# A change to a kernel

A Trainium2 kernel in raw Bass. Each change is traced through the code before it is run; then its result is given, and at the end why.

## The inputs

From the reference program:

~~~python
D_MODEL = 1024
BATCH = 1
SEQ = 256
DEPTH = 1
HEAD_DIM = 64
MIX_WIDTH = D_MODEL
RWKV_WIDTH = MIX_WIDTH // 2
MOBA_WIDTH = MIX_WIDTH - RWKV_WIDTH
RWKV_HEADS = RWKV_WIDTH // HEAD_DIM
MOBA_HEADS = MOBA_WIDTH // HEAD_DIM
DECAY_LORA = max(32, int(round(1.8 * D_MODEL ** 0.5 / 32)) * 32)
AAA_LORA = max(32, int(round(1.8 * D_MODEL ** 0.5 / 32)) * 32)
GATE_LORA = max(32, int(round(0.6 * D_MODEL ** 0.8 / 32)) * 32)
RWKV_LN_EPS = 64e-5
RWKV_PROJ = 3 * RWKV_WIDTH + DECAY_LORA + AAA_LORA + GATE_LORA
MOBA_PROJ = 3 * MOBA_WIDTH
IN_COLS = RWKV_PROJ + MOBA_PROJ
MOBA_BLOCK = 256
MOBA_TOPK = 3
MOBA_QUERY_CHUNK = 16
N_EXPERTS = 32
TOP_K = 4
D_FF = D_MODEL
SWIGLU_LIMIT = 7.0
SWIGLU_ALPHA = 1.702
EXPERT_ROWS = 128
NORM_EPS = 1e-6
N_MIXERS = 2
N_MEM = 256
MEM_HEADS = 4
MEM_HD = 64
SB_HEADS = 12
SB_HD = 64
SB_BLOCK = 128
HG_HEADS = 6
HG_DK = 128
HG_DV = 128
HG_CHUNK = 64
D_FF_2 = 4 * D_MODEL
D_MIX = SB_HEADS * SB_HD + MEM_HEADS * MEM_HD
LN_EPS = 1e-5
def setup_inputs(seed=0):
    out = dict(first_inputs(seed))
    for name, value in second_inputs(seed + 1).items():
        if name != "x":
            out[name + "_2"] = value
    return out
def setup_inputs(seed=0):
    import zlib
    import numpy as np
    out = dict(_drawn_inputs(seed))
    spreads = {}
    factors = {'norm1_g': 3.438,
     'rwkv_w_up': 8.0,
     'rwkv_k_k': 25.269,
     'rwkv_k_a': 3.539,
     'rwkv_ln_g': 18.589,
     'rwkv_ln_b': 45.591,
     'q_norm_g': 8.0,
     'k_norm_g': 8.0,
     'b_router': 30.878,
     'b_gate_up': 62.231,
     'b_down': 64.0,
     'ln_ffn_b_2': 2.782,
     'norm2_g': 4.894}
    for name, (base, spread) in spreads.items():
        noise = np.random.default_rng([zlib.crc32(name.encode()), seed]).standard_normal(out[name].shape)
        drawn = base * np.exp(spread * noise) if base else spread * noise
        out[name] = __import__('jax').numpy.asarray(drawn.astype(out[name].dtype))
    for name, factor in factors.items():
        out[name] = (out[name] * factor).astype(out[name].dtype)
    return out
~~~

## The kernel

This version passes the check below. Parts that the changes do not touch are left out, as marked.

~~~python
from contextlib import ExitStack
import math
import numpy as np
import concourse.bass as bass
from concourse import mybir
F32 = mybir.dt.float32
I32 = mybir.dt.int32
ALU = mybir.AluOpType
ACT = mybir.ActivationFunctionType
AX = mybir.AxisListType
P = 128
D = 1024
T = 256
KT = D // P
# ... lines 15 to 19 left out
LORA = 2 * LOW + GLOW
E_N = 32
FF = 1024
# ... lines 23 to 45 left out
N_ROWS = _r
# ... lines 47 to 68 left out
    def add(self, ins):
        self.n += 1
        ins.then_inc(self.sem, 1)
    def wait(self):
        self.eng.wait_ge(self.sem, self.n)
    def link(self, ins):
        self.add(ins)
        self.wait()
def build(nc, a, out):
    ctx = ExitStack()
    with ctx:
        def sb(name, shape, dt=F32):
            return ctx.enter_context(nc.sbuf_tensor(name, shape, dt))
        sems = {}
        def S(name):
            if name not in sems:
                sems[name] = ctx.enter_context(nc.semaphore(name))
            return sems[name]
# ... lines 87 to 92 left out
        def at(name):
            e = next(e for e in MILESTONES if name in MILESTONES[e])
            return S(f"{e}_milestones"), MILESTONES[e].index(name) + 1
        ring = sb("ring", [P, RING, SLOT])
        ident = sb("ident", [P, P])
# ... lines 98 to 112 left out
        par = sb("par", [P, N_ROWS + N_ROWS2])
# ... lines 114 to 116 left out
        mods = sb("mods", [P, 48])
        sc1 = sb("sc1", [P, KT])
        sc2 = sb("sc2", [P, KT])
# ... lines 120 to 141 left out
        hT = sb("hT", [P, KT, T])
        tok = sb("tok", [P, TT, D])
        yT = sb("yT", [P, KT, T])
        work = sb("work", [P, 6560])
        psum = ctx.enter_context(nc.psum_tensor("psum", [P, 8, 512], F32))
        def B(i):
            return psum[:, i, :]
        ws = ring[:, PRO_RING:RING, :].rearrange("p a b -> p (a b)")
        def view(base, off, shape):
            n = int(np.prod(shape))
            v = base[:, off:off + n]
            if len(shape) == 1:
                return v
            names = "abcd"[:len(shape)]
            kw = {names[i]: shape[i] for i in range(len(shape))}
            return v.rearrange(f"p ({' '.join(names)}) -> p {' '.join(names)}", **kw)
        hT_f = hT[:, :, :].rearrange("p a b -> p (a b)")
        tok_f = tok[:, :, :].rearrange("p a b -> p (a b)")
        work_f = work[:, :]
# ... lines 161 to 175 left out
        praw = [view(work_f, 0, [4, T + 1]), view(work_f, 1028, [4, T + 1])]
        qk = view(work_f, 2056, [8, T])
        vm = view(work_f, 4104, [TT, RW])
        s0 = view(work_f, 5128, [RT, HD])
        bonus = view(work_f, 5384, [RT, T])
        atr = view(work_f, 0, [4, 2 * P])
        ktr = view(work_f, 1028, [4, 2 * P])
        sc_p = view(hT_f, 0, [2, 3 * P])
        pt_p = view(hT_f, 768, [2, 3 * P])
        x_inv, xt_inv, y_inv = view(tok_f, 0, [4, P]), view(tok_f, 512, [4, P]), view(tok_f, 1024, [4, P])
        bt = [view(tok_f, 1536, [4, P]), view(hT_f, 1536, [4, P])]
        rr, w1, w2, uu = (view(ws, 9984 + 256 * i, [4, HD]) for i in range(4))
        prow = view(ws, 0, [P])
# ... lines 189 to 196 stand in the diff
        ended = yT[0:1, 2:8, :].rearrange("p a b -> p (a b)").rearrange("p (g e) -> p g e", g=N_ITEM)
        x_tm = yT[:, 0:2, :].rearrange("p a b -> p (a b)")
        ye = view(work_f, 3584, [512])
        sel = view(work_f, 4096, [TT, CAP])
        selw = view(work_f, 4224, [TT, 2, CAP])
        selT = view(work_f, 4480, [T])
        gt = view(work_f, 4736, [512])
        ut = view(work_f, 5248, [512])
        sgm = view(work_f, 5760, [512])
        one_e = view(work_f, 6272, [CAP])
        bgu = view(hT_f, 0, [512])
        mem_tok = view(hT_f, 0, [TT, D])
# ... lines 209 to 227 left out
        def chunk_cols(w, c0, n):
            return w[:, c0:c0 + n].rearrange("(k p) n -> p k n", p=P)
        W_IN = [(1536, LORA), (512, 512), (0, 512), (1024, 512), (1824, 512), (2336, 512), (2848, 512)]
        def pro_slot(n):
            return (n + 2) % PRO_RING
        def slot8(s, n=512):
            return ring[:, s, 0:KT * n].rearrange("p (k n) -> p k n", k=KT)
# ... lines 235 to 244 left out
        def _(sp_):
            def load(dst, src, sem):
                nc.sync.dma_start(dst, src).then_inc(sem, 16)
            for n in range(N_PRO):
# ... lines 249 to 265 stand in the diff
                    return a["w_gate_up"][0, e, 512 * h:512 * (h + 1), :].rearrange(
                        "(p c) n -> p c n", c=4)[:, c0:c0 + 2, :]
                return a["w_down"][0, e, 512 * (j - 4):512 * (j - 3), :].rearrange("(p c) n -> p c n", c=4)
            def moe_src_dyn(e, j):
                if j < 4:
                    h, c0 = j // 2, 2 * (j % 2)
                    return a["w_gate_up"][0, bass.ds(e, 1), 512 * h:512 * (h + 1), :].rearrange(
                        "o (p c) n -> p (o c) n", c=4)[:, c0:c0 + 2, :]
# ... lines 274 to 278 left out
            sp_.wait_ge(S("work_space_free"), 1)
            for m in range(RING):
                if m >= PRO_RING:
                    sp_.wait_ge(S("halves_used"), 2 * (N_PRO - PRO_RING + (m - PRO_RING) + 1))
                load(moe_dst(m), moe_src(m // CHUNKS_E, m % CHUNKS_E), S(f"moe_in{moe_slot(m)}"))
            sp_.wait_ge(*at("npass_ready"))
            def freed(j, g):
                if j < 4:
                    sp_.wait_ge(S("e_gu"), g * 5 + [1, 2, 3, 5][j])
                else:
                    sp_.wait_ge(S("e_down"), g * 2 + (j - 3))
# ... lines 290 to 309 left out
            for n in range(N_POST):
# ... lines 311 to 315 left out
                elif n < 9:
                    sp_.wait_ge(S("lin_done"), [2, 5, 6, 8, 10][n - 4])
                elif n < 11:
                    sp_.wait_ge(S("mix_done"), n - 6)
                elif n < 19:
                    sp_.wait_ge(S("up_done"), 2 * (n - 10))
                else:
                    sp_.wait_ge(S("down_used"), 2 * (n - 18))
                if n < 5:
                    c = 0
                    for c0, w in W_SB[n]:
                        load(slot8(s)[:, :, c:c + w], chunk_cols(a["w_in_sb_2"][0], c0, w), S(f"post_in{s}"))
                        c += w
                elif n < 7:
                    load(slot8(s), chunk_cols(a["w_out_2"][0], 512 * (n - 5), 512), S(f"post_in{s}"))
                elif n < 15:
                    load(slot8(s), chunk_cols(a["w_up_2"][0], 512 * (n - 7), 512), S(f"post_in{s}"))
                else:
                    r0 = 512 * (n - 15)
                    load(ring[:, s, :].rearrange("p (k n) -> p k n", k=4),
                         a["w_down_2"][0, r0:r0 + 512, :].rearrange("(k p) n -> p k n", p=P), S(f"post_in{s}"))
            for i in range(TT):
                for h in range(2):
                    sp_.wait_ge(S("out_ready"), 2 * i + h + 1)
                    nc.sync.dma_start(out[0, i * P:(i + 1) * P, 512 * h:512 * (h + 1)],
                                      tok[:, i, 512 * h:512 * (h + 1)]).then_inc(S("out_stored"), 16)
            sp_.wait_ge(S("out_stored"), 16 * 4)
        @block.gpsimd
        def _(g):
            ch = Chain(g, S("pool_chain"))
# ... lines 346 to 352 stand in the diff
            ch.link(g_.memset(pos_tri[:, :], 1.0))
            ch.link(g_.memset(lvl[:, :, :], 0.0))
            ch.link(g_.memset(lvl0n[:, :], 0.0))
            ch.link(g_.memset(mask_b[:, 0:P], 1.0))
            ch.link(g_.memset(mask_b[:, P:2 * P], -1.0))
            ch.link(g_.memset(mask_k[:, :], 1.0))
# ... lines 359 to 371 stand in the diff
            ch.link(g_.memset(blk[HD:P, HD:P], 1.0))
            select(rev_tri[:, :], [[-1, P]], 0, 1, ALU.is_ge)
            select(pos_tri[:, :], [[1, P]], 0, -1, ALU.is_gt)
            for m in (mask_b, mask_k):
                select(m[:, 0:P], [[1, P]], 0, -1, ALU.is_gt)
                select(m[:, P:2 * P], [[1, P]], 0, -1, ALU.is_ge)
            select(neg_tri[:, :], [[-1, P]], 0, 1, ALU.is_ge)
            select(sb_neg[:, 0:T], [[1, T]], 0, -1, ALU.is_gt, BIG)
            select(sb_neg[:, T:3 * P], [[1, P]], 0, -1, ALU.is_gt, BIG)
            ch.link(g_.iota(iota[:, :], pattern=[[1, T]], base=0, channel_multiplier=0,
                           allow_small_or_imprecise_dtypes=True))
            ch.link(g_.iota(alibi[:, 0:P], pattern=[[1, P]], base=0, channel_multiplier=-1,
                           allow_small_or_imprecise_dtypes=True))
            ch.link(g_.iota(alibi[:, P:3 * P], pattern=[[1, T]], base=-P, channel_multiplier=-1,
                           allow_small_or_imprecise_dtypes=True))
            for n, b in enumerate(LEVELS):
                v = lvl[:, n, :].rearrange("p (j x) -> p j x", x=2 * b)[:, :, b:2 * b]
                ch.link(g_.memset(v, -1.0 if n == 0 else 1.0))
            ch.link(g_.memset(lvl0n[:, :].rearrange("p (j x) -> p j x", x=2)[:, :, 0:1], -1.0))
# ... lines 391 to 399 left out
            for n, b in enumerate(LEVELS):
                v = lvl[:, n, :].rearrange("p (j x) -> p j x", x=2 * b)[:, :, b:2 * b]
                last = g_.affine_select(out=v, in_=v, pattern=[[2 * b, P // (2 * b)], [0, b]], base=b - 1,
                                        channel_multiplier=-1, compare_op=ALU.is_ge, fill=0.0)
                if n < len(LEVELS) - 1:
                    ch.link(last)
            last.then_inc(S("consts"), 1)
            for gi in range(4):
                for l in range(1, 7):
                    n = 6 * gi + l - 1
                    if l == 1:
                        g.wait_ge(S("atr_ready"), gi + 1)
                    if n >= 2:
                        g.wait_ge(S("bt_used"), n - 1)
                    g_.tensor_tensor(bt[n % 2], atr[:, :, 0:P], lvl[:, l:l + 1, :].broadcast_to([P, 4, P]),
                                     ALU.mult).then_inc(S("bt_ready"), 1)
        @block.tensor
        def _(pe):
# ... lines 418 to 424 stand in the diff
                    for i in range(TT):
                        last = tr(bank2(4 + b)[:, k % 2, i * P:(i + 1) * P], tok[:, i, k * P:(k + 1) * P])
                last.then_inc(S("x_turned"), 1)
            pe.wait_ge(S("par_in"), 16 * N_PAR_DMA)
            tr(B(1)[:, 0:N_ROWS], prow[0:N_ROWS, :], N_ROWS)
            last = tr(B(1)[:, N_ROWS:N_ROWS + N_ROWS2], prow2[0:N_ROWS2, :], N_ROWS2)
# ... lines 431 to 433 left out
            for k in range(KT):
                last = mm(B(3)[:, 0:T], ones[:, :], hT[:, k, :], start=k == 0, stop=k == KT - 1)
            last.then_inc(*mark("xss"))
# ... lines 437 to 444 stand in the diff
                    w = slot8(pro_slot(n))
                    for k in range(KT):
                        q = 32 * (k % 4)
                        last = mm(B([0, 4][n % 2])[q:q + 32, :], silc[:, k, :], w[:, k, :], start=k < 4, stop=k >= 4)
                        if k % 4 == 3:
                            last.then_inc(S("halves_used"), 1)
                if n >= 1:
                    m = n - 1
                    pe.wait_ge(S("ada_copied"), m + 1)
                    if m >= 2:
                        pe.wait_ge(S("ada_summed"), m - 1)
                    for j in range(4):
                        last = tr(B(5 + m % 2)[:, j * P:(j + 1) * P], ada_sb[m % 2][:, j * P:(j + 1) * P])
# ... lines 458 to 470 stand in the diff
                    else:
                        for jj in range(2):
                            j = 2 * half + jj
                            m = min(P, w0 - j * P)
                            if m <= 0:
                                continue
                            for k in range(KT):
                                last = mm(bank2(bank)[0:m, jj, :], w[:, k, j * P:j * P + m], hT[:, k, :],
                                          start=k == 0, stop=k == KT - 1)
                    last.then_inc(S("halves_used"), 1)
# ... lines 481 to 488 stand in the diff
            pe.wait_ge(S("xcopy_a"), 2)
            pe.wait_ge(S("xcopy_d"), 2)
# ... lines 491 to 494 left out
            pe.wait_ge(*at("mods_ready"))
            for m in range(RT):
# ... lines 497 to 503 stand in the diff
                mm(bank2(5 + m // 2)[:, m % 2, :], wl[:, 1, m * P:(m + 1) * P], lo[:, 1, :], start=True, stop=False)
                last = mm(bank2(5 + m // 2)[:, m % 2, :], wl[0:GLOW - P, 2, m * P:(m + 1) * P], lo[0:GLOW - P, 2, :],
                          start=False, stop=True)
            last.then_inc(*mark("lora_g"))
# ... lines 508 to 517 stand in the diff
            for c in range(TT):
                for m in range(RT):
                    last = tr(B(5 + c)[:, m * P:(m + 1) * P], v_m[:, m, c * P:(c + 1) * P])
# ... lines 521 to 532 left out
            for m in range(RT):
                tr(B(5)[:, m * P:(m + 1) * P], bi[:, m, 0, :])
            for m in range(RT):
                last = tr(B(6)[:, m * P:(m + 1) * P], ki[:, m, 0, :])
# ... lines 537 to 539 left out
            pe.wait_ge(S("mem_in"), 16)
            for b in range(4):
                for k in (2 * b, 2 * b + 1):
# ... lines 543 to 550 stand in the diff
                    last = mm(bank2(5)[:, jj, :], w[:, k, jj * P:(jj + 1) * P], memT[:, k, :],
                              start=k == 0, stop=k == KT - 1)
            last.then_inc(S("halves_used"), 1)
# ... lines 554 to 557 left out
            last.then_inc(S("halves_used"), 1)
# ... lines 559 to 568 left out
            for i in range(RT):
# ... lines 570 to 572 left out
                for par_ in range(2):
                    for j in range(3):
                        last = tr(B(3 + par_)[:, j * P:(j + 1) * P], sc_p[:, par_, j * P:(j + 1) * P])
# ... lines 576 to 587 left out
            for gi in range(4):
                c, hh = gi // 2, gi % 2
# ... lines 590 to 595 stand in the diff
                last.then_inc(S("grp_m"), 1)
                for q, par_, m, p0 in heads:
# ... lines 598 to 601 left out
                    last = mm(B(2 + par_)[:, (q % 2) * T:(q % 2 + 1) * T], ki[p0:p0 + HD, m, c, :],
                              kr[p0:p0 + HD, m, c, :, :].rearrange("p a b -> p (a b)"), start=True, stop=True)
# ... lines 604 to 609 stand in the diff
                    for q in range(4):
                        last = mm(B(6)[:, q * P:(q + 1) * P], bt[n % 2][:, q, :], x_inv[:, q, :], start=True, stop=True)
                    last.then_inc(S("bt_used"), 1)
                    pe.wait_ge(S("y_copied"), 5 * gi + l)
# ... lines 614 to 621 left out
                pe.wait_ge(S("ktr_ready"), gi + 1)
# ... lines 623 to 631 left out
                pe.wait_ge(S("xt_ready"), 6 * gi + 6)
                pe.wait_ge(S("r_copied"), gi + 1)
# ... lines 634 to 638 left out
                pe.wait_ge(S("w_copied"), 2 * gi + 1)
# ... lines 640 to 642 left out
                pe.wait_ge(S("w_copied"), 2 * gi + 2)
# ... lines 644 to 646 left out
                pe.wait_ge(S("u_ready"), gi + 1)
# ... lines 648 to 655 left out
                if c == 0:
# ... lines 657 to 660 left out
                        last = mm(o, kitok[:, h * HD:(h + 1) * HD], vtok[:, 0, h * HD:(h + 1) * HD],
                                  start=False, stop=True)
# ... lines 663 to 668 stand in the diff
            pe.wait_ge(*at("gn_sq"))
            gsq = tok_f[:, 0:1024]
# ... lines 671 to 674 left out
            for n in (20, 21):
                arrived(n)
                w = slot8(pro_slot(n))
                for half in range(2):
# ... lines 679 to 684 left out
                    last.then_inc(S("halves_used"), 1)
# ... lines 686 to 747 left out
            with pe.Fori(0, E_N // UNROLL) as i:
                for j in range(UNROLL):
# ... lines 750 to 754 left out
                    with pe.Fori(0, n):
# ... lines 756 to 765 left out
                        def gate_up(k, u):
                            w = ring[:, slots[k // 2], :].rearrange("p (k n) -> p k n", k=2)
                            for h in range(2):
                                c0 = FF * u + 512 * h
# ... lines 770 to 961 left out
            def up_first(job, i):
                for jj in range(2):
                    for k in range(KT):
                        if job == 0 and jj == 0 and i == 1:
                            pe.wait_ge(S("x4_d" if k & 2 else "x4_a"), k // 4 * 2 + k % 2 + 1)
                        c0 = (2 * job + jj) * P
# ... lines 968 to 980 left out
            for job in range(2):
                up_first(job, 1).then_inc(S("up_done"), 1)
            job = 2
            for n in range(8, 15):
                arrived2(n)
                w = post_w(n)
                for half in range(2):
                    if job >= 4:
                        pe.wait_ge(S("up_read"), job - 3)
                    b = job % 4
                    for jj in range(2):
                        for k in range(KT):
                            c0 = (2 * half + jj) * P
# ... lines 994 to 1021 left out
        def _(ac):
# ... lines 1023 to 1043 left out
            for name, key in [("qn", "q_norm_g"), ("kn", "k_norm_g")]:
                for c0 in (0, HD):
                    dma(prow[ROW[name]:ROW[name] + 1, c0:c0 + HD], a[key], S("par_in"))
# ... lines 1047 to 1057 left out
            for n, b in enumerate((4, 6)):
                ac.wait_ge(S("x_turned"), b - 3)
                A(xT[:, 2 * (b - 4):2 * (b - 4) + 2, :], bank2(b), ACT.Copy).then_inc(S("xcopy_a"), 1)
                A(hT[:, 2 * (b - 4):2 * (b - 4) + 2, :], bank2(b), ACT.Square).then_inc(S("xsq_a"), 1)
            ac.wait_ge(*at("par_turned"))
            ch.link(A(par[:, :], B(1)[:, 0:N_ROWS + N_ROWS2], ACT.Copy))
            A(sigc[:, :], par[:, ROW["c"]:ROW["c"] + KT], ACT.Sigmoid).then_inc(*mark("sigc_ready"))
# ... lines 1065 to 1085 stand in the diff
                    elif len(dst.shape) == 3:
                        last = A(dst, bank2(b), ACT.Copy)
                    else:
                        last = A(dst, B(b), ACT.Copy)
                    last.then_inc(S("proj_copied"), 1)
                    job += 1
            proj_copies([praw[0][:, 0:2, 1:T + 1], praw[0][0:GLOW - P, 2, 1:T + 1]])
            proj_copies([praw[1][:, 0:2, 1:T + 1], praw[1][:, 2:4, 1:T + 1]])
# ... lines 1094 to 1097 left out
            proj_copies([praw[0][:, 0:2, 1:T + 1], praw[0][:, 2:4, 1:T + 1]])
            ac.wait_ge(*at("lora_w"))
            for m in range(RT):
                last = A(sg[:, m, :], bank2(5 + m // 2)[:, m % 2, :], ACT.Sigmoid,
                         bias=par[:, ROW["w0"] + m:ROW["w0"] + m + 1])
# ... lines 1103 to 1123 left out
            A(tok_f, view(work_f, 2056, [2048]), ACT.Square).then_inc(*mark("qksq"))
# ... lines 1125 to 1135 left out
            A(vtok[:, 0, :], B(5), ACT.Copy)
            A(vtok[:, 1, :], B(6), ACT.Copy).then_inc(*mark("vtok_ready"))
# ... lines 1138 to 1142 left out
            A(bitok, B(5), ACT.Copy, scale=-1.0)
            A(kitok, B(6), ACT.Copy).then_inc(*mark("biki_tok"))
            for b in range(4):
# ... lines 1146 to 1152 stand in the diff
                for par_ in range(2):
                    for ti in range(TT):
                        v = sc_p[:, par_, 0:P] if ti == 0 else sc_p[:, par_, P:3 * P]
                        c0 = 16 + ti * 2 + par_
                        last = A(v, v, ACT.Exp, bias=small[:, c0:c0 + 1], scale=ATT_SCALE,
                                 accum_out=small[:, c0 + 4:c0 + 5])
                last.then_inc(S("moba_e"), 1)
                ac.wait_ge(S("moba_t"), i + 1)
                A(pt_p[:, 0, :], B(3)[:, 0:3 * P], ACT.Copy)
                A(pt_p[:, 1, :], B(4)[:, 0:3 * P], ACT.Copy).then_inc(S("moba_tc"), 1)
                ac.wait_ge(S("moba_o"), i + 1)
                A(yT[:, 4 + i, :], B(5 + i % 2)[:, 0:T], ACT.Copy).then_inc(S("moba_oc"), 1)
            for gi in range(4):
                c, hh = gi // 2, gi % 2
# ... lines 1167 to 1172 stand in the diff
                ac.wait_ge(S("w_done"), 2 * gi + 1)
                A(w1, B(7)[:, 0:T].rearrange("p (q t) -> p q t", q=4), ACT.Copy).then_inc(S("w_copied"), 1)
                ac.wait_ge(S("bt_used"), 6 * gi + 6)
                A(w2, B(4)[:, 0:T].rearrange("p (q t) -> p q t", q=4), ACT.Copy).then_inc(S("w_copied"), 1)
                ac.wait_ge(S("yo_done"), gi + 1)
                A(yT[:, 2 * hh:2 * hh + 2, c * P:(c + 1) * P], B(5)[:, 0:T].rearrange("p (q t) -> p q t", q=2),
                  ACT.Copy).then_inc(S("yo_copied"), 1)
# ... lines 1180 to 1182 left out
            for j in range(2):
                last = A(gmean[:, 2 * j:2 * j + 2, :], bank2(j), ACT.Copy, scale=1.0 / HD)
# ... lines 1185 to 1193 left out
            A(hT[:, :, :], xT[:, :, :], ACT.Square).then_inc(*mark("x2sq"))
            ac.wait_ge(*at("x2ss"))
            A(rstd[:, :], B(0)[:, 0:T], ACT.Sqrt, bias=small[:, 0:1], scale=1.0 / D).then_inc(S("rs_ready"), 1)
            ac.wait_ge(S("xn_ready"), 2)
# ... lines 1198 to 1203 left out
            for b in (0, 2):
                ac.wait_ge(S("h2_turned"), b + 1)
                A(tok[:, :, 2 * b * P:(2 * b + 2) * P], B(4 + b).rearrange("p (i x) -> p i x", i=2),
                  ACT.Copy).then_inc(S("h2tok_a"), 1)
# ... lines 1208 to 1211 left out
            def x_out(g):
                ac.wait_ge(S("e_gather"), g)
                A(by_four(x_tm), B(0).rearrange("p (q c) -> p q c", c=4), ACT.Copy).then_inc(S("e_xtm"), 1)
            def xe_out(g):
                ac.wait_ge(S("e_xturn"), g)
                A(xe.rearrange("p c h s -> p (c h s)"), B(0), ACT.Copy).then_inc(S("e_xe"), 1)
            ac.wait_ge(*at("zeroed"))
            ac.sem_inc(S("e_ye"), 1)
# ... lines 1220 to 1223 left out
            with ac.Fori(0, total) as g:
# ... lines 1225 to 1228 left out
                A(act.rearrange("p c h s -> p (c h s)"), B(3), ACT.Copy).then_inc(S("e_actT"), 1)
                xe_out(g + 2)
                ac.wait_ge(S("e_down"), g * 2 + 2)
                A(ye, B(3), ACT.Copy).then_inc(S("e_ye"), 1)
            ch.link(nc.scalar.copy(small[:, 9:10], small[:, 0:1]))
            nc.scalar.preload_act_table_set('natural_log_exp_and_others')
            ac.sem_inc(S("act_free"), 1)
# ... lines 1236 to 1238 left out
            def lin_a(j, dst, scale):
                ac.wait_ge(S("lin_done"), j + 1)
                A(dst, bank2(j % 2), ACT.Copy, scale=scale).then_inc(S("lin_a"), 1)
# ... lines 1242 to 1260 left out
            def mem_turned_out(i):
                ac.wait_ge(S("mem_t"), i + 1)
                A(mpt.rearrange("p (a b) t -> p a (b t)", a=2), psum[:, 6:8, :], ACT.Copy).then_inc(S("mem_tc"), 1)
            def mem_values_out(i):
                ac.wait_ge(S("mem_o"), i + 1)
                A(yT[:, 6 + i, :], B(6)[:, 0:T], ACT.Copy).then_inc(S("mem_oc"), 1)
# ... lines 1267 to 1293 left out
            for i in range(0, 6, 2):
                ac.wait_ge(S("sb_o"), i + 1)
                A(yT[:, i, :], B([0, 1, 6, 7, 2, 3][i])[:, 0:T], ACT.Copy).then_inc(S("sb_oc_a"), 1)
# ... lines 1297 to 1314 left out
            for job in range(16):
                ac.wait_ge(S("up_done"), job + 1)
                if job >= 2:
                    ac.wait_ge(S("up_read"), job - 1)
                A(fr[:, job % 2, :, :], bank2(job % 4), ACT.Relu).then_inc(S("up_relu"), 1)
# ... lines 1320 to 1322 left out
        def _(ve):
            ch = Chain(ve, S("dve_chain"))
            V = nc.vector
            def col(name, m, n=1):
                r = (ROW if name in ROW else ROW2)[name]
                return par[:, r + m:r + m + n]
# ... lines 1329 to 1336 left out
            V.tensor_tensor(hT[:, 2:4, :], xT[:, 2:4, :], xT[:, 2:4, :], ALU.mult)
            V.tensor_tensor(hT[:, 6:8, :], xT[:, 6:8, :], xT[:, 6:8, :], ALU.mult).then_inc(*mark("xsq_d"))
            ve.wait_ge(*at("sigc_ready"))
            V.tensor_tensor(silc, col("c", 0, KT).unsqueeze(2).broadcast_to([P, KT, 32]),
                            sigc[:, :].unsqueeze(2).broadcast_to([P, KT, 32]), ALU.mult)\
                .then_inc(*mark("silc_ready"))
            ve.wait_ge(S("rs_ready"), 1)
            ch.link(V.reciprocal(rstd[:, :], rstd[:, :]))
# ... lines 1345 to 1360 stand in the diff
                    ve.wait_ge(S("mixed"), copied // 2 - 1)
                n = len(widths)
# ... lines 1363 to 1369 left out
                for j, w in enumerate(widths):
                    last = V.scalar_tensor_tensor(out=dst[0:w, j, :], in0=k2[0:w, j, :],
# ... lines 1372 to 1378 stand in the diff
            V.tensor_tensor(kk, k_m, col("k_k", 0, 4).unsqueeze(2).broadcast_to([P, RT, T]), ALU.mult)\
                .then_inc(*mark("kk_raw"))
            mix_chunk(praw[0], r_m, 0, [P] * 4, 6)
            ve.wait_ge(*at("sg_ready"))
            ve.wait_ge(S("consts"), 1)
# ... lines 1384 to 1394 left out
            mix_chunk(praw[1], v_m, 8, [P] * 4, 8)
# ... lines 1396 to 1423 left out
            V.tensor_scalar(qk[:, 4:8, :], qk[:, 4:8, :], col("kn", 0), None, ALU.mult).then_inc(*mark("qk_ready"))
# ... lines 1425 to 1453 left out
            for gi in range(4):
                c, hh = gi // 2, gi % 2
                ve.wait_ge(S("grp_m"), 3 * gi + 1)
# ... lines 1457 to 1460 left out
                ve.wait_ge(S("grp_m"), 3 * gi + 2)
# ... lines 1462 to 1465 left out
                ve.wait_ge(S("atr_ready"), gi + 1)
                ch.add(V.tensor_tensor(xt_inv, atr[:, :, 0:P], b4(lvl[:, 0, :]), ALU.mult))
                ch.wait()
                V.tensor_tensor(x_inv, x_inv, b4(ident[:, :]), ALU.add).then_inc(S("x_ready"), 1)
                V.tensor_tensor(xt_inv, xt_inv, b4(ident[:, :]), ALU.add).then_inc(S("xt_ready"), 1)
                ve.wait_ge(S("grp_m"), 3 * gi + 3)
# ... lines 1472 to 1475 left out
                for l in range(1, 6):
                    ve.wait_ge(S("xt_ready"), 6 * gi + l)
                    ve.wait_ge(S("x_ready"), 6 * gi + l)
                    if l < 5:
                        ve.wait_ge(S("xp"), 4 * gi + l)
                        V.tensor_tensor(x_inv, x_inv, B(7).rearrange("p (q t) -> p q t", q=4), ALU.subtract)\
                            .then_inc(S("x_ready"), 1)
                    else:
                        ve.sem_inc(S("x_ready"), 1)
# ... lines 1485 to 1490 stand in the diff
                if c == 0:
                    ve.wait_ge(S("send_done"), gi + 1)
                    ve.wait_ge(*at("fac_ready"))
# ... lines 1494 to 1499 stand in the diff
            V.tensor_tensor(yr, yr, gmean, ALU.subtract).then_inc(*mark("gn_cent"))
            ve.wait_ge(*at("gn_rs"))
# ... lines 1502 to 1504 left out
            for m in range(RT):
                ch.add(V.tensor_scalar(yT[:, m, :], yT[:, m, :], col("ln_g", m), col("ln_b", m), ALU.mult, ALU.add))
# ... lines 1507 to 1510 left out
            ve.sem_inc(S("work_space_free"), 1)
            for b in range(4):
                ve.wait_ge(S("halves_used"), 2 * 20 + b + 1)
                for jj in range(2):
                    k = 2 * b + jj
                    last = V.scalar_tensor_tensor(out=xT[:, k, :], in0=bank2(4 + b)[:, jj, :],
                                                  scalar=mods[:, 16 + k:17 + k], in1=xT[:, k, :],
# ... lines 1518 to 1522 left out
            V.tensor_tensor(hT[:, :, :], xT[:, :, :], rb, ALU.mult).then_inc(S("xn_ready"), 1)
# ... lines 1524 to 1569 left out
            ve.sem_inc(*mark("npass_ready"))
            ch.add(V.memset(ye, 0.0))
            ch.link(V.memset(selT, 0.0))
            ve.sem_inc(*mark("zeroed"))
            ve.wait_ge(*at("wt_turned"))
            V.tensor_copy(gt[0:E_N, 0:T], B(0)[0:E_N, 0:T]).then_inc(*mark("wtT_ready"))
            def select(e, p):
                for ti in range(TT):
                    last = V.tensor_scalar(sel[:, ti, :], iota[:, bass.ds(p * CAP, CAP)],
                                           posm[:, ti, bass.ds(e, 1)], None, ALU.is_equal)
                last.then_inc(S("e_sel"), 1)
# ... lines 1581 to 1590 left out
            ve.sem_inc(S("e_selT"), 1)
# ... lines 1592 to 1711 left out
            for k in (2, 3, 6, 7):
                ve.wait_ge(S("ln_turned"), 2 + k // 2)
                V.tensor_scalar(xT[:, k, P:T], B(2 + k // 2)[:, (k % 2) * P:(k % 2 + 1) * P], col("lnm_g", k),
                                col("lnm_b", k), ALU.mult, ALU.add).then_inc(S("x4_d"), 1)
# ... lines 1716 to 1724 left out
            for job in range(16):
                ve.wait_ge(S("up_relu"), job + 1)
# ... lines 1727 to 1757 left out
~~~

## The check

Each version is built for the chip and then run in the instruction-level simulator with its race detector on. The run must end, and the outputs must be finite and agree with the reference within bounds. A version can fail by a data race, a semaphore race, a deadlock, NaN or inf, wrong values, a read of memory that it has not written, or a refusal by the build. The simulator fills memory that was never written with NaN and refuses most reads of bytes that still belong to an earlier tile.

## Change 1, to the kernel above

~~~diff
--- before.py
+++ after.py
@@ -189,8 +189,10 @@
         prow2 = view(ws, 128, [P])
         wl = view(work_f, 2056, [3, RW])
         b_down = view(work_f, 0, [D])[0:E_N, :]
-        silc = view(work_f, 5384, [KT, 32])
+        silc_t = sb("silc_t", [P, KT, 32])
+        silc = silc_t[:, :, :]
         ada_sb = [view(ws, 8192 + 512 * i, [512]) for i in range(2)]
+        ada_late = [view(hT_f, 512 * i, [512]) for i in range(2)]
         act = view(work_f, 2048, [4, 2, CAP])
         act_tm = view(work_f, 2560, [512])
         xe = view(work_f, 3072, [4, 2, CAP])
@@ -249,17 +251,20 @@
                 if n >= PRO_RING:
                     sp_.wait_ge(S("halves_used"), 2 * (n - PRO_RING + 1))
                 s = pro_slot(n)
-                if n < 12:
+                if n == 12:
+                    sp_.wait_ge(S("halves_used"), 2 * 11)
+                    load(mem_tok, a["mem_2"][0].rearrange("(i p) d -> p i d", p=P), S("mem_in"))
+                if n < 4:
                     load(slot8(s), chunk_cols(a["w_ada"][0], 512 * n, 512), S(f"pro_in{s}"))
-                elif n < 19:
-                    c0, w = W_IN[n - 12]
+                elif n < 11:
+                    c0, w = W_IN[n - 4]
                     load(slot8(s, w), chunk_cols(a["w_in"][0], c0, w), S(f"pro_in{s}"))
-                elif n == 19:
+                elif n == 11:
                     load(slot8(s), chunk_cols(a["w_mem_kv_2"][0], 0, 512), S(f"pro_in{s}"))
+                elif n < 20:
+                    load(slot8(s), chunk_cols(a["w_ada"][0], 512 * (n - 8), 512), S(f"pro_in{s}"))
                 else:
                     load(slot8(s), chunk_cols(a["w_out"][0], 512 * (n - 20), 512), S(f"pro_in{s}"))
-            sp_.wait_ge(S("halves_used"), 2 * 19)
-            load(mem_tok, a["mem_2"][0].rearrange("(i p) d -> p i d", p=P), S("mem_in"))
             def moe_src(e, j):
                 if j < 4:
                     h, c0 = j // 2, 2 * (j % 2)
@@ -346,7 +351,12 @@
             g_ = nc.gpsimd
             g_.memset(prow, 0.0).then_inc(S("prow_zero"), 1)
             ch.link(g_.memset(ident[:, :], 0.0))
+            ch.link(g_.affine_select(out=ident[:, :], in_=ident[:, :], pattern=[[-1, P]], base=0, channel_multiplier=1,
+                                     compare_op=ALU.not_equal, fill=1.0))
             ch.link(g_.memset(ones[:, :], 1.0))
+            for b in range(2):
+                ch.link(g_.memset(praw[b][:, :, 0:1], 0.0))
+            g.sem_inc(S("ident_ones"), 1)
             ch.link(g_.memset(blk[:, :], 0.0))
             ch.link(g_.memset(id4[:, :], 0.0))
             ch.link(g_.memset(rev_tri[:, :], 1.0))
@@ -359,13 +369,10 @@
             ch.link(g_.memset(neg_tri[:, :], -1.0))
             ch.link(g_.memset(neg_ones[:, :], -1.0))
             ch.link(g_.memset(sb_neg[:, :], 0.0))
-            for b in range(2):
-                ch.link(g_.memset(praw[b][:, :, 0:1], 0.0))
             ch.wait()
             def select(v, pattern, base, mult, op, fill=0.0):
                 ch.link(g_.affine_select(out=v, in_=v, pattern=pattern, base=base, channel_multiplier=mult,
                                         compare_op=op, fill=fill))
-            select(ident[:, :], [[-1, P]], 0, 1, ALU.not_equal, 1.0)
             for q in range(4):
                 select(id4[:, :], [[-1, E_N]], -E_N * q, 1, ALU.not_equal, 1.0)
             ch.link(g_.memset(blk[0:HD, 0:HD], 1.0))
@@ -418,7 +425,7 @@
             mm = nc.tensor.matmul
             def tr(o, i, n=P):
                 return nc.tensor.transpose(o, i, ident[0:n, 0:n])
-            pe.wait_ge(S("consts"), 1)
+            pe.wait_ge(S("ident_ones"), 1)
             pe.wait_ge(S("x_in"), 16)
             for b in range(4):
                 for k in (2 * b, 2 * b + 1):
@@ -437,8 +444,8 @@
             def arrived(n):
                 pe.wait_ge(S(f"pro_in{pro_slot(n)}"), 16 * (sum(pro_slot(x) == pro_slot(n) for x in range(n + 1))))
             pe.wait_ge(*at("silc_ready"))
-            for n in range(13):
-                if n < 12:
+            for n in range(5):
+                if n < 4:
                     arrived(n)
                     if n >= 2:
                         pe.wait_ge(S("ada_copied"), n - 1)
@@ -458,13 +465,13 @@
                     last.then_inc(S("ada_turned"), 1)
             def proj(n, job):
                 arrived(n)
-                w0 = W_IN[n - 12][1]
+                w0 = W_IN[n - 4][1]
                 w = slot8(pro_slot(n), w0)
                 for half in range(2):
                     if job >= 4:
                         pe.wait_ge(S("proj_copied"), job - 3)
                     bank = 1 + job % 4
-                    if n == 18:
+                    if n == 10:
                         for k in range(KT):
                             last = mm(B(bank), hT[:, k, half * P:(half + 1) * P], w[:, k, :],
                                       start=k == 0, stop=k == KT - 1)
@@ -481,8 +488,9 @@
                     job += 1
                 return job
             pe.wait_ge(*at("h_ready"))
+            pe.wait_ge(S("h_ready_d"), 1)
             job = 0
-            for n in (12, 13, 14):
+            for n in (4, 5, 6):
                 job = proj(n, job)
             pe.wait_ge(S("wl_in"), 16 * 4)
             pe.wait_ge(*at("tanh_ready"))
@@ -497,7 +505,7 @@
                 last = mm(bank2([7, 0][m // 2])[:, m % 2, :], wl[LOW:P, 0, m * P:(m + 1) * P], lo[LOW:P, 0, :],
                           start=True, stop=True)
             last.then_inc(*mark("lora_a"))
-            job = proj(15, job)
+            job = proj(7, job)
             pe.wait_ge(*at("sg_ready"))
             pe.wait_ge(*at("gate_sig"))
             for m in range(RT):
@@ -508,10 +516,11 @@
             pe.wait_ge(*at("kksq"))
             pe.wait_ge(*at("a_ready"))
             kki = ki.rearrange("p m c t -> p (m c t)")
+            pe.wait_ge(S("consts"), 1)
             mm(B(7), blk[:, :], kki[:, 0:512], start=True, stop=True)
             mm(B(0), blk[:, :], kki[:, 512:1024], start=True, stop=True).then_inc(*mark("kkss"))
-            for n in (16, 17, 18):
-                if n == 16:
+            for n in (8, 9, 10):
+                if n == 8:
                     pe.wait_ge(*at("g_copied"))
                 job = proj(n, job)
             pe.wait_ge(S("mixed"), 4)
@@ -543,8 +552,8 @@
                     for i in range(TT):
                         last = tr(bank2(1 + b)[:, k % 2, i * P:(i + 1) * P], mem_tok[:, i, k * P:(k + 1) * P])
                 last.then_inc(S("mem_turned"), 1)
-            arrived(19)
-            w = slot8(pro_slot(19))
+            arrived(11)
+            w = slot8(pro_slot(11))
             pe.wait_ge(S("memT_ready"), 4)
             for jj in range(2):
                 for k in range(KT):
@@ -590,6 +599,7 @@
                 heads = [(q, q // 2, 2 * hh + q % 2, HD * (q // 2)) for q in range(4)]
                 if gi:
                     pe.wait_ge(S("yo_copied"), gi)
+                    pe.wait_ge(S("ada_summed"), 4 + 2 * gi)
                 for q, par_, m, p0 in heads:
                     last = mm(B(par_)[:, (q % 2) * T:(q % 2 + 1) * T], bi[p0:p0 + HD, m, c, :],
                               kr[p0:p0 + HD, m, c, :, :].rearrange("p a b -> p (a b)"), start=True, stop=True)
@@ -604,6 +614,22 @@
                 last.then_inc(S("grp_m"), 1)
                 for l in range(1, 6):
                     n = 6 * gi + l - 1
+                    m = 2 * gi + (l - 2) // 2
+                    if l in (2, 4):
+                        arrived(12 + m)
+                        for k in range(KT):
+                            q = 32 * (k % 4)
+                            last = mm(B(0)[q:q + 32, :], silc[:, k, :], slot8(pro_slot(12 + m))[:, k, :],
+                                      start=k < 4, stop=k >= 4)
+                            if k % 4 == 3:
+                                last.then_inc(S("halves_used"), 1)
+                    elif l in (3, 5):
+                        pe.wait_ge(S("ada_copied"), 4 + m + 1)
+                        if l == 5:
+                            pe.wait_ge(S("ada_summed"), 4 + m)
+                        for j in range(4):
+                            last = tr(B(1)[:, j * P:(j + 1) * P], ada_late[m % 2][:, j * P:(j + 1) * P])
+                        last.then_inc(S("ada_turned"), 1)
                     pe.wait_ge(S("x_ready"), 6 * gi + l)
                     pe.wait_ge(S("xt_ready"), 6 * gi + l)
                     pe.wait_ge(S("bt_ready"), n + 1)
@@ -663,6 +689,7 @@
                     last.then_inc(S("send_done"), 1)
             yrf = yT[:, 0:RT, :].rearrange("p m t -> p (m t)")
             pe.wait_ge(S("yo_copied"), 4)
+            pe.wait_ge(S("ada_summed"), 12)
             for j in range(2):
                 last = mm(B(j), blk[:, :], yrf[:, 512 * j:512 * (j + 1)], start=True, stop=True)
             last.then_inc(*mark("gn_mean"))
@@ -1065,21 +1092,21 @@
             ac.wait_ge(*at("xss"))
             ac.wait_ge(*at("eps_ready"))
             A(rstd[:, :], B(3)[:, 0:T], ACT.Sqrt, bias=small[:, 0:1], scale=1.0 / D).then_inc(S("rs_ready"), 1)
-            for n in range(12):
+            for n in range(4):
                 ac.wait_ge(S("halves_used"), 2 * n + 2)
                 if n >= 2:
                     ac.wait_ge(S("ada_turned"), n - 1)
                 A(ada_sb[n % 2], B([0, 4][n % 2]), ACT.Copy).then_inc(S("ada_copied"), 1)
             ac.wait_ge(S("xn_ready"), 1)
             ac.wait_ge(*at("mods_ready"))
-            for k in range(KT):
+            for k in range(KT // 2):
                 last = A(hT[:, k, :], hT[:, k, :], ACT.Identity, bias=mods[:, k:k + 1], scale=sc1[:, k:k + 1])
             last.then_inc(*mark("h_ready"))
             job = 0
             def proj_copies(dsts):
                 nonlocal job
                 for dst in dsts:
-                    ac.wait_ge(S("halves_used"), 24 + job + 1)
+                    ac.wait_ge(S("halves_used"), 2 * 4 + job + 1)
                     b = 1 + job % 4
                     if dst.shape[0] < P:
                         last = A(dst, B(b)[0:dst.shape[0], 0:T], ACT.Copy)
@@ -1146,7 +1173,7 @@
                 ac.wait_ge(S("mem_turned"), b + 1)
                 A(memT[:, 2 * b:2 * b + 2, :], bank2(1 + b), ACT.Copy).then_inc(S("memT_ready"), 1)
             for j, dst in enumerate((km, vmem)):
-                ac.wait_ge(S("halves_used"), 2 * 19 + j + 1)
+                ac.wait_ge(S("halves_used"), 2 * 11 + j + 1)
                 A(dst[:, :, :], bank2(5 + j), ACT.Copy).then_inc(S("mem_kv"), 1)
             for i in range(RT):
                 ac.wait_ge(S("moba_m"), i + 1)
@@ -1167,6 +1194,12 @@
                 for l in range(1, 6):
                     ac.wait_ge(S("bt_used"), 6 * gi + l)
                     A(y_inv, B(6).rearrange("p (q t) -> p q t", q=4), ACT.Copy).then_inc(S("y_copied"), 1)
+                    if l in (2, 4):
+                        m = 2 * gi + (l - 2) // 2
+                        ac.wait_ge(S("halves_used"), 2 * (12 + m) + 2)
+                        if m >= 2:
+                            ac.wait_ge(S("ada_turned"), 4 + m - 1)
+                        A(ada_late[m % 2], B(0), ACT.Copy).then_inc(S("ada_copied"), 1)
                 ac.wait_ge(S("r_done"), gi + 1)
                 A(rr[:, 0:2, :], B(5)[:, 0:P].rearrange("p (q t) -> p q t", q=2), ACT.Copy)
                 A(rr[:, 2:4, :], B(6)[:, 0:P].rearrange("p (q t) -> p q t", q=2), ACT.Copy).then_inc(S("r_copied"), 1)
@@ -1345,16 +1378,21 @@
             ve.wait_ge(S("xcopy_a"), 2)
             rb = rstd[:, :].unsqueeze(1).broadcast_to([P, KT, T])
             V.tensor_tensor(hT[:, :, :], xT[:, :, :], rb, ALU.mult).then_inc(S("xn_ready"), 1)
-            for n in range(12):
+            def ada_sum(n, bank):
                 ve.wait_ge(S("ada_turned"), n + 1)
-                turned = B(5 + n % 2).rearrange("p (j q r) -> p j q r", j=4, q=4)
+                turned = B(bank).rearrange("p (j q r) -> p j q r", j=4, q=4)
                 V.tensor_reduce(mods[:, 4 * n:4 * n + 4], turned[:, :, :, 0], AX.X, ALU.add).then_inc(S("ada_summed"), 1)
-            ve.wait_ge(S("ada_summed"), 12)
-            ch.link(V.tensor_tensor(mods[:, :], mods[:, :], par[:, 0:48], ALU.add))
-            ch.add(V.scalar_tensor_tensor(out=sc1[:, :], in0=mods[:, 8:16], scalar=1.0, in1=col("norm1_g", 0, 8),
-                                          op0=ALU.add, op1=ALU.mult))
-            V.scalar_tensor_tensor(out=sc2[:, :], in0=mods[:, 32:40], scalar=1.0, in1=col("norm2_g", 0, 8),
+            for n in range(4):
+                ada_sum(n, 5 + n % 2)
+            ve.wait_ge(S("ada_summed"), 4)
+            ch.link(V.tensor_tensor(mods[:, 0:16], mods[:, 0:16], par[:, 0:16], ALU.add))
+            V.scalar_tensor_tensor(out=sc1[:, :], in0=mods[:, 8:16], scalar=1.0, in1=col("norm1_g", 0, 8),
                                    op0=ALU.add, op1=ALU.mult).then_inc(*mark("mods_ready"))
+            ve.wait_ge(*at("mods_ready"))
+            ve.wait_ge(S("xn_ready"), 1)
+            for k in range(KT // 2, KT):
+                last = V.tensor_scalar(hT[:, k, :], hT[:, k, :], sc1[:, k:k + 1], mods[:, k:k + 1], ALU.mult, ALU.add)
+            last.then_inc(S("h_ready_d"), 1)
             def mix_chunk(pr, dst, mu0, widths, copied):
                 ve.wait_ge(S("proj_copied"), copied)
                 if copied > 2:
@@ -1372,7 +1410,7 @@
                                                   scalar=par[0:w, ROW["mu"] + mu0 + j:ROW["mu"] + mu0 + j + 1],
                                                   in1=pr[0:w, j, 1:T + 1], op0=ALU.mult, op1=ALU.add)
                 last.then_inc(S("mixed"), 1)
-            ve.wait_ge(*at("mods_ready"))
+            ve.wait_ge(S("ident_ones"), 1)
             mix_chunk(praw[0], lo, 12, [P, P, GLOW - P], 2)
             mix_chunk(praw[1], k_m, 4, [P] * 4, 4)
             ve.wait_ge(S("mixed"), 2)
@@ -1485,6 +1523,8 @@
                     ve.wait_ge(S("xtp"), 5 * gi + l)
                     V.tensor_tensor(xt_inv, xt_inv, B(4).rearrange("p (q t) -> p q t", q=4), ALU.subtract)\
                         .then_inc(S("xt_ready"), 1)
+                    if l in (3, 5):
+                        ada_sum(4 + 2 * gi + (l - 2) // 2, 1)
                 ve.wait_ge(S("w_done"), 2 * gi + 2)
                 V.tensor_tensor(uu, w1, B(7)[:, 0:T].rearrange("p (q t) -> p q t", q=4), ALU.subtract)\
                     .then_inc(S("u_ready"), 1)
@@ -1494,6 +1534,10 @@
                     V.tensor_tensor(s0[:, 2 * hh:2 * hh + 2, :], B(6)[:, 0:P].rearrange("p (q t) -> p q t", q=2),
                                     fac[:, 2 * hh:2 * hh + 2].unsqueeze(2).broadcast_to([P, 2, HD]), ALU.mult)\
                         .then_inc(S("s0_ready"), 1)
+            ve.wait_ge(S("ada_summed"), 12)
+            ch.link(V.tensor_tensor(mods[:, 16:48], mods[:, 16:48], par[:, 16:48], ALU.add))
+            ch.link(V.scalar_tensor_tensor(out=sc2[:, :], in0=mods[:, 32:40], scalar=1.0, in1=col("norm2_g", 0, 8),
+                                           op0=ALU.add, op1=ALU.mult))
             yr = yT[:, 0:RT, :]
             gmean = view(tok_f, 1024, [RT, T])
             ve.wait_ge(*at("gn_meanc"))
~~~

### Trace

1. Hunks in order.
   - `silc` moves from `work_f` 5384 to a new tensor `silc_t` (1 KiB per partition). `ada_late` is added at `hT_f` 0..1023.
   - SP load order becomes ada 0-3, w_in 4-10, mem_kv 11, ada 12-19, w_out 20-21. `mem_tok` is loaded at n == 12.
   - Pool finishes `ident`, `ones` and the `praw` zero columns first, then increments `ident_ones`.
   - PE waits on `ident_ones` at the start and on `consts` before the `blk` matmul. Projections are renumbered, and `h_ready_d` is waited on.
   - PE, ACT and DVE process ada chunks 4-11 inside the four groups, using B(0), B(1), `ada_late`, `ada_copied`, `ada_turned` and `ada_summed`.
   - h is split: ACT takes k 0-3 and DVE takes k 4-7. `mods` 16:48 and `sc2` move after the groups.

2. Does each loaded chunk match its reader? `n < 4` loads ada columns 512n. `W_IN[n - 4]` for n=4..10 gives indices 0..6, and `proj` uses the same index. The token-major case was 18-12=6 and is now 10-4=6. Ada n=12 loads 512*4 and n=19 loads 512*11. PE uses `arrived(12 + m)` with m=0..7, and DVE sums index 4+m into `mods[:, 4n:4n+4]`. m=0 fills mods 16:20 and m=7 fills 44:48. Indices agree.

3. Do the `halves_used` counts hold? Ada 0-3 give 8, seven projections reach 22, mem_kv 24, eight late chunks 40, w_out 44. ACT waits 2*4+job+1, which is 9 for job 0 and 22 for job 13. Memory copies wait 23 and 24. Late copy m waits 2*(12+m)+2: 26, 28, up to 40. The residual still waits 41..44. All increments come from PE, whose matmuls complete in program order.

4. Can SP stall PE? Before n=12 SP waits for 22, which needs only chunks 0..10, already issued, as is 11. PE's `mem_in` wait comes after projection 10, so the load is reached. The write covers all of hT (2*1024 floats). At 22 the last reading matmul is done, and PE had waited for both `h_ready` and `h_ready_d`, so both writers precede it. A load of n >= PRO_RING waits for 2*(n-PRO_RING+1), which is in use order. `arrived` counts one DMA per chunk on a slot's semaphore, and a reload waits for the previous consumer. No cycle appears.

5. Are the early constants safe? `ch.link` waits for each Pool instruction's completion before the next, so memset then affine_select on `ident` is ordered, as is the later `g.sem_inc`. PE transposes and the `ones` matmul follow `ident_ones`. The first projection copies write `praw` columns 1..T, disjoint from the Pool columns. DVE reads column 0 only after `ve.wait_ge(S("ident_ones"), 1)`.
   Who else leaned on the old PE `consts` wait? PE's first use of `blk` is the kkss matmul, with the new wait just before. The lora matmuls use `wl` and `lo`. DVE has its own `consts` wait before the decay work and the masks. Whether hidden views alias these constants cannot be seen.

6. Early ada, n=0..4. n=0 goes to B(0), n=1 to B(4); n=2 waits ada_copied 1, n=3 waits 2. Turns m=0..3 use B(5), B(6), B(5), B(6); m=2 waits ada_summed 1, m=3 waits 2. ACT's n=2 waits ada_turned 1. DVE sums four, waits 4, adds bias to mods 0:16 with a link, then makes `sc1`. Norm-1 shift is 0:8 and scale 8:16, so four chunks suffice. PE waits ada_copied 4 before turn 3, so B(4) is free for job 3.

7. h split. ACT waits `xn_ready` 1 and `mods_ready`, then writes k 0-3. DVE waits for the same two, which also covers its own just-written `sc1` and hT; the Trainium skill warns that a same-engine scalar read needs a semaphore. It writes k 4-7 as x*sc1+mods, the affine form ACT computes. Operands are all SBUF on the same partitions. PE waits for both. Milestone order within DVE and ACT is unchanged.

8. Group 0 by hand, bank 0. The bi matmuls fill B(0) and B(1); DVE's work up to `x_ready` 1 follows `grp_m` 1 and `atr_ready`. PE at l=1 waits x_ready 1, so at l=2 the ada matmuls into B(0) come after the atr reads. Lines 1457-1460, 1462-1465 and 1472-1475 are hidden; the printed ki matmuls use B(2) and B(3) for the later ktr. The matmuls put each k into quadrant 32*(k%4), with start for k<4. Each quadrant is cleared only in itself, as the Trainium skill's PSUM page states, and k>=4 adds.

9. Handshake at m=0. ACT after y copy l=2 waits 26, then copies B(0) to `ada_late[0]` and ada_copied becomes 5. PE at l=3 waits 4+0+1=5 and turns it into B(1), ada_turned 5. DVE at the end of l=3 runs ada_sum(4,1), waiting 5; ada_summed 5. At l=4, m=1 (gi 0): B(0) is free since ada_copied 5 was waited on. At l=5 PE waits ada_copied 6 and ada_summed 4+1=5, so B(1) is free.
   Could this lock? ACT's copy needs bt_used 2, issued by PE at l=2 before its l=3 wait. DVE's l=3 sum needs turns issued before PE's l=3 work. DVE's l=3 needs xp/xtp from PE l=3, which is past the ada waits up to l=3. PE l=5 waits for DVE's l=3 sum only. No cycle.

10. Middle and last. Group 1, m=2: before bi matmuls PE waits ada_summed 6, the count after group 0. ACT waits ada_turned 4+2-1=5, so `ada_late[0]` has been read. Group 3, m=7: ACT waits ada_turned 10, PE waits ada_copied 12 and ada_summed 11; the final sum makes 12. `gn_mean` into B(0) and B(1) waits 12. B(0)'s last ACT reader is covered by PE's ada_copied wait.

11. Does `ada_late` overwrite live bytes? It covers hT_f 0..1023. `sc_p` is 0..767, `pt_p` 768..1535, and `bt[1]` 1536..2047. ACT reaches the groups only after `moba_o` 4, the last reader of `pt_p`; `sc_p` was turned before. `bt[1]` is disjoint. The views at lines 161-175 are unseen. `silc` lives in its own tensor, so `bonus` and the late matmuls do not clash.

12. Late modulation. DVE waits ada_summed 12, links the bias add on 16:48, links `sc2`. The gate `mods[:, 16+k]` is used later on DVE. The second norm on ACT follows `xn_ready` 2, which DVE increments afterwards. Printed names `m`, `q`, `k` are reassigned in PE's loop, but `n` and `c` stay, and printed uses of q have their own loops.

13. Weighing: no printed line gives a fault. The riskiest new access is the ada matmul into B(0) beside DVE's reads of it, closed by `pe.wait_ge(S("x_ready"), 6 * gi + l)` at l=1 together with DVE's `atr_ready` wait. Next is B(1) reuse, closed by `pe.wait_ge(S("ada_summed"), 4 + 2 * gi)`. What remains is hidden aliasing and 1 KiB of SBUF. The forecast is a pass.

Verdict before the run: it passes the check (chance of passing: 84 in 100).

### Result

The version passed the check. It also gave the right result on a Trainium2 chip.

## Why change 1 passed

A near version failed with a data race:

~~~text
RaceCondition: Single-core race (core 0)
READ(work) without proper synchronization with prior op WRITE(work) which is Pool instruction #22, but this READ is only synchronized with Pool instructions through #9.
Prior Instruction I-612 :  PL Memset wait:S[pool_chain]>=15 out=[dt.float32@work_set:[[6560, 128], [257, 4]]] mode=Const constant=0  update:S[pool_chain]++1
Current Instruction I-3989 : DVE TensorTensor wait:S[proj_copied]>=2 out=[dt.float32@ring_set+31488:[[32768, 128], [1, 512]]] in=[dt.float32@work_set:[[6560, 128], [257, 2], [1, 256]], dt.float32@work_set+1:[[6560, 128], [257, 2], [1, 256]]] op=AluOpType.subtract  update:S[dve_chain]++1
~~~

From that version to this one:

~~~diff
--- before.py
+++ after.py
@@ -355,4 +355,6 @@
                                      compare_op=ALU.not_equal, fill=1.0))
             ch.link(g_.memset(ones[:, :], 1.0))
+            for b in range(2):
+                ch.link(g_.memset(praw[b][:, :, 0:1], 0.0))
             g.sem_inc(S("ident_ones"), 1)
             ch.link(g_.memset(blk[:, :], 0.0))
@@ -368,6 +370,4 @@
             ch.link(g_.memset(neg_ones[:, :], -1.0))
             ch.link(g_.memset(sb_neg[:, :], 0.0))
-            for b in range(2):
-                ch.link(g_.memset(praw[b][:, :, 0:1], 0.0))
             ch.wait()
             def select(v, pattern, base, mult, op, fill=0.0):
@@ -1411,5 +1411,5 @@
                                                   in1=pr[0:w, j, 1:T + 1], op0=ALU.mult, op1=ALU.add)
                 last.then_inc(S("mixed"), 1)
-            ve.wait_ge(*at("mods_ready"))
+            ve.wait_ge(S("ident_ones"), 1)
             mix_chunk(praw[0], lo, 12, [P, P, GLOW - P], 2)
             mix_chunk(praw[1], k_m, 4, [P] * 4, 4)
~~~

The easiest place to break was the zero column of `praw`. PE used to start behind `consts`, so every projection, its copy and DVE's `mix_chunk` came after all of Pool's constants. Change 1 starts PE at `ident_ones`, which takes that cover away from anything Pool writes later.

The near version increments `ident_ones` before `ch.link(g_.memset(praw[b][:, :, 0:1], 0.0))`. Its message shows this: the Pool Memset I-612 writes `work` with pattern `[257, 4]`, one column of `praw[0]`. The DVE subtract I-3989 reads from column 0, waits `proj_copied` >= 2, and is ordered with Pool only through #9, while the memset is #22. `proj_copied` covers ACT's columns 1..T, not column 0. The same gap for `praw[1]` is likely; the message does not name it.

This version puts both memsets before `g.sem_inc(S("ident_ones"), 1)`. `ch.link` waits for each to complete, and DVE runs `ve.wait_ge(S("ident_ones"), 1)` before the first `mix_chunk`. The replaced `mods_ready` wait is not lost: DVE already waits for it before its half of h.

The deciding rule comes from the message: a read of what another engine wrote needs a wait chain that reaches the particular write. The architecture page agrees that engines synchronize only through semaphores. The near version on a chip: not run.

The trace in hindsight. Step 5 decided it: it placed column 0 of `praw` behind `ident_ones`, which is the pair the near version raced on. Step 13 named the B(0) and B(1) reuse as riskiest instead; its closing waits are in the code.

Step 9 is false in "PE l=5 waits for DVE's l=3 sum only": in group 0 PE at l=5 also waits `ada_copied` 6, `x_ready` 5, `xt_ready` 5 and `bt_ready` 5. Its no-cycle finding stands.

Steps 5, 8 and 11 left doubts on left-out lines: aliases of the constants, DVE's reads of banks 0 and 1, and views over `hT_f`. The pass shows no fault from these in the simulator; the chip run gave the right result, though one good run cannot exclude a rare race. It also settles the SBUF growth.

To carry over. When an early start replaces a wait on all constants by a wait on a few, list every buffer the old wait covered through other engines, padding columns included, and find for each first read a wait that reaches its write.
